# A change to a kernel

A Trainium2 kernel in Tile. Each change is traced through the code before it is run; then its result is given, and at the end why.

## The inputs

From the reference program:

~~~python
D_MODEL = 1024
BATCH = 1
SEQ = 1024
DEPTH = 1
CONV_WIDTH = D_MODEL
CONV_K = 3
HEAD_DIM = 64
N_Q_HEADS = 8
N_KV_HEADS = 2
GQA_GROUP = N_Q_HEADS // N_KV_HEADS
WINDOW = 128
BLOCK = WINDOW
ROPE_THETA = 10000.0
Q_WIDTH = N_Q_HEADS * HEAD_DIM
KV_WIDTH = N_KV_HEADS * HEAD_DIM
D_FF = 2816
FFN_CONV_K = 3
EPS = 1e-5
IN_SIZES = (CONV_WIDTH, CONV_WIDTH, CONV_WIDTH, Q_WIDTH, KV_WIDTH, KV_WIDTH, D_MODEL, D_MODEL)
IN_WIDTH = sum(IN_SIZES)
IN_SPLITS = tuple(int(c) for c in np.cumsum(IN_SIZES)[:-1])
kernel_name = "hybrid_shortconv_swa_sinks_convffn"
_drawn_inputs = setup_inputs
def setup_inputs(seed: int = 0) -> dict:
    key = jax.random.key(seed)
    ks = jax.random.split(key, 20)
    f32 = jnp.float32
    def nrm(k, shape, scale):
        return jax.random.normal(k, shape, f32) * scale
    x = jax.random.normal(ks[0], (BATCH, SEQ, D_MODEL), f32)
    positions = jnp.broadcast_to(jnp.arange(SEQ, dtype=jnp.int32), (BATCH, SEQ))
    return {
        "x": x,
        "positions": positions,
        "norm_mix_w": 1.0 + nrm(ks[1], (DEPTH, D_MODEL), 0.02),
        "w_in": nrm(ks[2], (DEPTH, D_MODEL, IN_WIDTH), D_MODEL ** -0.5),
        "b_in": nrm(ks[3], (DEPTH, IN_WIDTH), 0.02),
        "conv_mix_w": nrm(ks[4], (DEPTH, CONV_K, CONV_WIDTH), CONV_K ** -0.5),
        "w_conv_out": nrm(ks[5], (DEPTH, CONV_WIDTH, D_MODEL), CONV_WIDTH ** -0.5),
        "w_attn_out": nrm(ks[6], (DEPTH, Q_WIDTH, D_MODEL), Q_WIDTH ** -0.5),
        "b_attn_out": nrm(ks[7], (DEPTH, D_MODEL), 0.02),
        "sinks": nrm(ks[8], (DEPTH, N_Q_HEADS), 1.0),
        "w_mix_out": nrm(ks[9], (DEPTH, D_MODEL, D_MODEL), D_MODEL ** -0.5),
        "norm_ffn_w": 1.0 + nrm(ks[10], (DEPTH, D_MODEL), 0.02),
        "w_ffn_up": nrm(ks[11], (DEPTH, D_MODEL, 2 * D_FF), D_MODEL ** -0.5),
        "ffn_conv_w": nrm(ks[12], (DEPTH, FFN_CONV_K, D_FF), FFN_CONV_K ** -0.5),
        "ffn_conv_b": nrm(ks[13], (DEPTH, D_FF), 0.02),
        "w_ffn_down": nrm(ks[14], (DEPTH, D_FF, D_MODEL), D_FF ** -0.5),
        "norm_final_w": 1.0 + nrm(ks[15], (D_MODEL,), 0.02),
    }
def setup_inputs(seed=0):
    import zlib
    import numpy as np
    out = dict(_drawn_inputs(seed))
    spreads = {}
    factors = {'norm_mix_w': 2.783,
     'b_attn_out': 44.096,
     'sinks': 64.0,
     'norm_ffn_w': 12.652,
     'ffn_conv_b': 17.574,
     'norm_final_w': 8.172,
     'b_in': 3.464}
    for name, (base, spread) in spreads.items():
        noise = np.random.default_rng([zlib.crc32(name.encode()), seed]).standard_normal(out[name].shape)
        drawn = base * np.exp(spread * noise) if base else spread * noise
        out[name] = __import__('jax').numpy.asarray(drawn.astype(out[name].dtype))
    for name, factor in factors.items():
        out[name] = (out[name] * factor).astype(out[name].dtype)
    return out
~~~

## The kernel

This version passes the check below.

~~~python
from contextlib import ExitStack
import numpy as np
import concourse.bass as bass
import concourse.tile as tile
from concourse import mybir
from concourse._compat import with_exitstack
F32 = mybir.dt.float32
F32R = mybir.dt.float32r
I32 = mybir.dt.int32
AF = mybir.ActivationFunctionType
ALU = mybir.AluOpType
P = 128
D = 1024
T = 1024
KC = D // P
NT = T // P
DFF = 2816
NF = DFF // P
NG = NF // 2
HD = 64
WIN = 128
EPS = 1e-5
N_ACT = 16
N_TMP = 2
N_WARM = (16, 2, 5)
SCALE = HD ** -0.5
MAGIC = 12582912.0
TWO_PI = 6.283185307179586
NEG = -3.0e38
COL_BIN = 0
COL_CW = COL_BIN + 46
COL_BAO = COL_CW + 24
COL_FW = COL_BAO + 8
COL_FB = COL_FW + 3 * NF
COL_SINK = COL_FB + NF
N_COL = COL_SINK + 8
CST_ID = 0
CST_FREQ = 128
CST_MASK = CST_FREQ + 32
N_CST = CST_MASK + 512
U_Q, U_K, U_V = 0, 4, 5
U_C, U_X, U_B = 6, 14, 22
U_GC, U_GA = 30, 38
def pieces_of_inv_two_pi(n):
    from fractions import Fraction
    rest = 1 / (2 * Fraction(314159265358979323846264338327950288419716939937510, 10 ** 50))
    out = []
    for _ in range(n):
        e = 0
        while rest * Fraction(2) ** e < 2 ** 11:
            e += 1
        k = int(rest * Fraction(2) ** e)
        out.append(float(Fraction(k) / Fraction(2) ** e))
        rest -= Fraction(k) / Fraction(2) ** e
    return out
@with_exitstack
def hybrid_kernel(ctx, tc, x, pos, cst, pcol, norms, w_in, w_ao, w_co, w_mix, w_up, w_down, out):
    nc = tc.nc
    const = ctx.enter_context(tc.tile_pool(name="const", bufs=1))
    big = ctx.enter_context(tc.tile_pool(name="big", bufs=1))
    midp = ctx.enter_context(tc.tile_pool(name="midp", bufs=2))
    actp = ctx.enter_context(tc.tile_pool(name="actp", bufs=N_ACT))
    tmpp = ctx.enter_context(tc.tile_pool(name="tmpp", bufs=N_TMP))
    rawp = ctx.enter_context(tc.tile_pool(name="rawp", bufs=2))
    wp = ctx.enter_context(tc.tile_pool(name="wp", bufs=3))
    small = ctx.enter_context(tc.tile_pool(name="small", bufs=3))
    psum = ctx.enter_context(tc.tile_pool(name="psum", bufs=4, space=bass.MemoryType.PSUM))
    def act(name, dt=F32, shape=(P, T)):
        return actp.tile(list(shape), dt, name=name, tag="act")
    def tmp(name, dt=F32, shape=(P, T)):
        return tmpp.tile(list(shape), dt, name=name, tag="tmp")
    def mid(name, dt=F32, shape=(P, 4, T)):
        return midp.tile(list(shape), dt, name=name, tag="mid")
    def ps(name, shape=(P, T)):
        return psum.tile(list(shape), F32, name=name, tag="mm")
    cst_sb = const.tile([P, N_CST], F32, name="cst_sb")
    pcol_sb = const.tile([P, N_COL], F32, name="pcol_sb")
    ident = cst_sb[:, CST_ID:CST_ID + P]
    masks = [cst_sb[:, CST_MASK + 256 * i:CST_MASK + 256 * (i + 1)] for i in range(2)]
    eps = const.tile([P, 1], F32, name="eps")
    def pc(i):
        return pcol_sb[:, i:i + 1]
    def norm_weights(i):
        wb = act(f"nw{i}")
        tc.keep_in_program_order(nc.scalar.dma_start(wb, norms[i:i + 1, :].broadcast_to([P, D])))
        return wb
    def load_unit(src, name):
        raw = rawp.tile([P, 1024], F32, name=f"raw_{name}", tag="raw")
        nc.sync.dma_start(raw, src)
        return raw
    def split_unit(raw, name, spare=False, eng=None):
        if spare:
            hi, lo = act(f"wh_{name}", F32R), act(f"wl_{name}", F32R)
        else:
            hl = wp.tile([P, 2, 1024], F32R, name=f"w_{name}", tag="w")
            hi, lo = hl[:, 0], hl[:, 1]
        split(raw, hi, lo, eng)
        return hi, lo
    def unit(src, name, spare=False):
        return split_unit(load_unit(src, name), name, spare)
    def split(src, hi, lo, eng=None):
        first = nc.scalar.copy(hi, src)
        (eng or nc.vector).tensor_sub(lo, src, hi.bitcast(F32))
        return first
    def mm3(dst, ah, al, bh, bl, first, last):
        nc.tensor.matmul(dst, ah, bh, start=first, stop=False)
        nc.tensor.matmul(dst, ah, bl, start=False, stop=False)
        nc.tensor.matmul(dst, al, bh, start=False, stop=last)
    def rstd_of(sums, name):
        st = small.tile([P, 6], F32, name=f"st_{name}", tag="st")
        if len(sums) > 1:
            nc.vector.tensor_add(st[:, 0:1], sums[0], sums[1])
            sums = [st[:, 0:1]]
        nc.scalar.activation(st[:, 2:3], sums[0], AF.Sqrt, bias=eps, scale=1.0 / D)
        nc.vector.tensor_scalar(st[:, 1:2], sums[0], 1.0 / D, EPS, op0=ALU.mult, op1=ALU.add)
        nc.vector.reciprocal(st[:, 3:4], st[:, 2:3])
        nc.vector.scalar_tensor_tensor(st[:, 4:5], st[:, 3:4], st[:, 1:2], st[:, 3:4], op0=ALU.mult, op1=ALU.mult)
        nc.vector.tensor_scalar(st[:, 4:5], st[:, 4:5], -0.5, 1.5, op0=ALU.mult, op1=ALU.add)
        nc.vector.tensor_mul(st[:, 5:6], st[:, 3:4], st[:, 4:5])
        return st[:, 5:6]
    def square_sum(xt, junk, name):
        ss = small.tile([P, 1], F32, name=f"ss_{name}", tag="ss", bufs=4)
        nc.scalar.activation(junk, xt, AF.Square, accum_out=ss)
        return ss
    def norm_rows(xt, wb, name):
        y = act(f"y_{name}")
        r = rstd_of([square_sum(xt, y, name)], name)
        nc.vector.scalar_tensor_tensor(y, xt, r, wb, op0=ALU.mult, op1=ALU.mult)
        return y
    turned = {}
    def norm_cols(y, u, t, name, step=None):
        if step is not True:
            tp = turned[name] = ps(f"tp_{name}", (P, KC, P))
            for kc in range(KC):
                nc.tensor.transpose(tp[:, kc], y[:, kc * P:(kc + 1) * P], ident)
        if step is not False:
            cols = slice(t * P, (t + 1) * P)
            split(turned[name], u[:, 0, :, cols], u[:, 1, :, cols])
    def gemm_part(acc, w, u, cols, kcs=range(KC)):
        for kc in kcs:
            f = slice(kc * P, (kc + 1) * P)
            mm3(acc[:, cols], w[0][:, f], w[1][:, f], u[:, 0, kc, cols], u[:, 1, kc, cols], kc == 0, kc == KC - 1)
    halves = [slice(h * 512, (h + 1) * 512) for h in range(2)]
    def gemm_feat(w, u, name):
        acc = ps(f"ps_{name}")
        for cols in halves:
            gemm_part(acc, w, u, cols)
        return acc
    def rope_angles():
        v = nc.vector
        c = pieces_of_inv_two_pi(5)
        rt = mid("rt")
        cost, sint = [rt[:, i].rearrange("p (t a b f) -> p t a b f", t=NT, a=2, b=2) for i in range(2)]
        ang, rr, f, acc, a1, ri = [rt[:, 2 + i // 4, (i % 4) * 256:(i % 4 + 1) * 256].rearrange("p (t f) -> p t f", t=NT) for i in range(6)]
        a1r, ri, a2 = a1.bitcast(F32R), ri.bitcast(I32), ang
        yield v.tensor_copy(posf, posi)
        yield v.tensor_mul(ang, posf.unsqueeze(2).broadcast_to([P, NT, 32]),
                           cst_sb[:, CST_FREQ:CST_FREQ + 32].unsqueeze(1).broadcast_to([P, NT, 32]))
        yield v.tensor_copy(a1r, ang)
        yield v.tensor_sub(ang, ang, a1)
        yield v.tensor_scalar_mul(f, a1, c[0])
        yield v.tensor_copy(ri, f)
        yield v.tensor_copy(rr, ri)
        yield v.tensor_sub(acc, f, rr)
        v = nc.gpsimd
        for a, ci in ((a2, c[0]), (a1, c[1]), (a2, c[1]), (a1, c[2])):
            yield v.tensor_scalar_mul(f, a, ci)
            yield v.tensor_scalar_add(rr, f, MAGIC)
            yield v.tensor_scalar_sub(rr, rr, MAGIC)
            yield v.tensor_sub(f, f, rr)
            yield v.tensor_add(acc, acc, f)
        v = nc.vector
        for a, ci in ((a2, c[2]), (a1, c[3]), (a2, c[3]), (a1, c[4])):
            yield v.scalar_tensor_tensor(acc, a, ci, acc, op0=ALU.mult, op1=ALU.add)
        yield v.tensor_scalar_add(f, acc, MAGIC)
        yield v.tensor_scalar_sub(f, f, MAGIC)
        yield v.tensor_sub(ang, acc, f)
        yield v.tensor_scalar_add(acc, acc, 0.25)
        yield v.tensor_scalar_add(f, acc, MAGIC)
        yield v.tensor_scalar_sub(f, f, MAGIC)
        yield v.tensor_sub(rr, acc, f)
        for i in range(2):
            for dst, src, sign in ((cost, rr, 1), (sint, ang, 2 * i - 1)):
                nc.scalar.activation(dst[:, :, :, i], src.unsqueeze(2).broadcast_to([P, NT, 2, 32]), AF.Sin, scale=sign * TWO_PI)
        tables.extend([cost, sint])
    def turn_on(n=99):
        for _ in zip(range(n), angles):
            pass
    def rope_table(src, name):
        tp = ps(f"tp_{name}", (P, NT, P))
        for t in range(NT):
            nc.tensor.transpose(tp[:, t], src[:, t].rearrange("p a b f -> p (a b f)"), ident)
        dst = act(name)
        nc.scalar.copy(dst, tp.rearrange("p t q -> p (t q)"))
        return dst
    posi = const.tile([P, NT], I32, name="posi")
    warm = const.tile([P, 1], F32, name="warm")
    posf = const.tile([P, NT], F32, name="posf")
    u = big.tile([P, 2, KC, T], F32R, name="u1", tag="u")
    tables = []
    angles = rope_angles()
    xts, ys, early, ps_early = {}, {}, {}, {}
    zero = const.tile([P, 512], mybir.dt.bfloat16, name="zero")
    def keep_warm(n):
        z = ps("warm_up", (P, 512))
        for _ in range(n):
            nc.tensor.matmul(z, zero[:, :P], zero, start=True, stop=True)
    def load_x(t):
        xts[t] = act(f"x_{t}")
        nc.sync.dma_start(xts[t], x[t * P:(t + 1) * P, :])
    def rows_of(t):
        ys[t] = norm_rows(xts[t], wb, f"a{t}")
    def cols_of(t, step=None):
        norm_cols(ys[t], u, t, f"a{t}", step)
    def part(name, qt):
        if qt == 0:
            ps_early[name] = ps(f"ps_{name}")
        cols = slice(qt * 256, (qt + 1) * 256)
        for a, b in ((0, 0), (1, 0), (0, 1)):
            for kc in range(KC):
                f = slice(kc * P, (kc + 1) * P)
                nc.tensor.matmul(ps_early[name][:, cols], early[name][a][:, f], u[:, b, kc, cols],
                                 start=(a + b + kc) == 0, stop=b == 1 and kc == KC - 1)
    with tc.manual_schedule(engines={mybir.EngineType.PE, mybir.EngineType.Activation, mybir.EngineType.DVE, mybir.EngineType.SP, mybir.EngineType.Pool}):
        nc.vector.memset(eps, EPS)
        nc.scalar.activation(warm, eps, AF.Sqrt)
        nc.gpsimd.memset(zero, 0.0)
        keep_warm(N_WARM[0])
        load_x(0)
        nc.scalar.dma_start(posi, pos)
        nc.scalar.dma_start(cst_sb[:, CST_FREQ:CST_MASK], cst[:, CST_FREQ:CST_MASK])
        wb = act("nw0")
        nc.sync.dma_start(wb, norms[0:1, :].broadcast_to([P, D]))
        load_x(1)
        nc.sync.dma_start(cst_sb[:, :CST_FREQ], cst[:, :CST_FREQ])
        raw_k = load_unit(w_in[U_K], "k")
        load_x(2)
        load_x(3)
        raw_q0 = load_unit(w_in[U_Q], "q0")
        load_x(4)
        turn_on(2)
        rows_of(0)
        turn_on(1)
        rows_of(1)
        cols_of(0, False)
        keep_warm(N_WARM[1])
        cols_of(0, True)
        early["k"] = split_unit(raw_k, "k", eng=nc.gpsimd)
        turn_on(5)
        cols_of(1)
        keep_warm(N_WARM[2])
        raw_q1 = load_unit(w_in[U_Q + 1], "q1")
        load_x(5)
        load_x(6)
        load_x(7)
        nc.sync.dma_start(pcol_sb, pcol)
        nc.sync.dma_start(cst_sb[:, CST_MASK:], cst[:, CST_MASK:])
        rows_of(2)
        turn_on(20)
        early["q0"] = split_unit(raw_q0, "q0")
        rows_of(3)
        part("k", 0)
        cols_of(2)
        early["q1"] = split_unit(raw_q1, "q1")
        rows_of(4)
        part("q0", 0)
        cols_of(3)
        rows_of(5)
        part("q1", 0)
        part("k", 1)
        cols_of(4)
        rows_of(6)
        part("q0", 1)
        cols_of(5)
        rows_of(7)
        turn_on(4)
        part("q1", 1)
        part("k", 2)
        cols_of(6)
        turn_on(7)
        part("q0", 2)
        cols_of(7)
        turn_on()
        part("q1", 2)
        part("k", 3)
        table_cos = rope_table(tables[0], "cos")
        w_q2 = unit(w_in[U_Q + 2], "q2")
        part("q0", 3)
        table_sin = rope_table(tables[1], "sin")
        part("q1", 3)
    def rope_load(acc, col, name):
        r, sw = act(f"r_{name}"), act(f"sw_{name}")
        nc.scalar.activation(r, acc, AF.Identity, bias=pc(col))
        for b in range(4):
            o = b ^ 1
            nc.gpsimd.dma_start(sw[b * 32:(b + 1) * 32], r[o * 32:(o + 1) * 32])
        return r, sw, name
    def rope(part):
        r, sw, name = part
        q = tmp(f"q_{name}")
        nc.vector.tensor_mul(q, r, cos)
        nc.vector.tensor_mul(sw, sw, sin)
        nc.vector.tensor_add(q, q, sw)
        return q
    own = [slice(0, HD), slice(HD, P)]
    other = [own[1], own[0]]
    qs = [mid(f"qs{g}", F32R) for g in range(2)]
    ks = [act(f"ks{g}", F32R) for g in range(2)]
    kl = act("kl", F32R)
    def rope_keys(part):
        k = rope(part)
        for g in range(2):
            split(k[own[g]], ks[g][own[g]], kl[own[g]])
        for g in range(2):
            nc.vector.tensor_copy(ks[g][other[g]], ks[g][own[g]].bitcast(F32))
    def rope_queries(part, c):
        q = rope(part)
        for g in range(2):
            split(q[own[g]], qs[g][own[g], c], qs[g][other[g], c])
    turn = {"k": rope_load(ps_early["k"], COL_BIN + U_K, "k")}
    for i in range(2):
        turn[i] = rope_load(ps_early[f"q{i}"], COL_BIN + U_Q + i, f"q{i}")
    cos, sin = table_cos, table_sin
    ps_q2 = gemm_feat(w_q2, u, "q2")
    rope_keys(turn["k"])
    turn[2] = rope_load(ps_q2, COL_BIN + U_Q + 2, "q2")
    for i in range(2):
        rope_queries(turn[i], i)
    turn[3] = rope_load(gemm_feat(unit(w_in[U_Q + 3], "q3"), u, "q3"), COL_BIN + U_Q + 3, "q3")
    for i in range(2, 4):
        rope_queries(turn[i], i)
    pv = gemm_feat(unit(w_in[U_V], "v"), u, "v")
    vraw = act("vraw")
    nc.scalar.activation(vraw, pv, AF.Identity, bias=pc(COL_BIN + U_V))
    steps = [(n, g) for n in range(NT) for g in range(2)]
    fillers = [(U_GA + j, act) for j in range(8)] + [(U_C, tmp), (U_X, None)]
    filled = [None] * len(fillers)
    w_fill, ps_fill = {}, {}
    def fill_split(f, raw):
        w_fill[f] = split_unit(raw, f"fill{f}")
    def fill_part(f, h, kcs):
        if h == 0 and kcs[0] == 0:
            ps_fill[f] = ps(f"ps_fill{f}")
        gemm_part(ps_fill[f], w_fill[f], u, halves[h], kcs)
    def fill_evict(f):
        col, alloc = fillers[f]
        filled[f] = alloc(f"fill{f}")
        return nc.scalar.activation(filled[f], ps_fill[f], AF.Identity, bias=pc(COL_BIN + col))
    class Step:
        def __init__(self, i):
            self.n, self.g = steps[i]
            self.name = f"{self.n}{self.g}"
            self.queries = slice(self.n * P, (self.n + 1) * P)
        def scores(self):
            rows, g = own[self.g], self.g
            w0 = max(0, self.n - 1) * P
            kc = slice(w0, w0 + 256)
            self.s = ps(f"s{self.name}", (P, 4, 256))
            for c in range(4):
                nc.tensor.matmul(self.s[:, c], qs[g][:, c, self.queries], ks[g][:, kc], start=True, stop=False)
                nc.tensor.matmul(self.s[:, c], qs[g][rows, c, self.queries], kl[rows, kc], start=False, stop=True)
        def maxima(self):
            self.p = tmp(f"p{self.name}", F32, (P, 4, 256))
            self.st = st = small.tile([P, 5, 4], F32, name=f"sm{self.name}", tag="sm")
            for c in range(4):
                nc.vector.tensor_tensor_reduce(
                    out=self.p[:, c], in0=self.s[:, c], in1=masks[0 if self.n == 0 else 1], scale=SCALE,
                    scalar=pc(COL_SINK + 4 * self.g + c), op0=ALU.add, op1=ALU.max, accum_out=st[:, 0, c:c + 1])
            nc.vector.tensor_scalar_mul(st[:, 1], st[:, 0], -1.0)
            nc.vector.tensor_add(st[:, 3], st[:, 1], pcol_sb[:, COL_SINK + 4 * self.g:COL_SINK + 4 * self.g + 4])
        def exps(self):
            p, st = self.p, self.st
            for c in range(4):
                nc.scalar.activation(p[:, c], p[:, c], AF.Exp, bias=st[:, 1, c:c + 1], accum_out=st[:, 2, c:c + 1])
            nc.scalar.activation(st[:, 4], st[:, 3], AF.Exp)
        def norms(self):
            p, st = self.p, self.st
            nc.vector.tensor_add(st[:, 2], st[:, 2], st[:, 4])
            nc.vector.reciprocal(st[:, 3], st[:, 2])
            nc.vector.tensor_mul(p, p, st[:, 3].unsqueeze(2).broadcast_to([P, 4, 256]))
        def turn(self):
            self.pt = pt = ps(f"pt{self.name}", (P, 2, 4, P))
            for k2 in range(2):
                for c in range(4):
                    nc.tensor.transpose(pt[:, k2, c], self.p[:, c, k2 * P:(k2 + 1) * P], ident)
        def split(self):
            self.hl = [act(f"p{x}{self.name}", F32R, (P, 2, 4, P)) for x in "hl"]
            split(self.pt, *self.hl)
        def values(self):
            n0 = max(0, self.n - 1)
            self.o = ps(f"o{self.name}", (P, 4, P))
            for i in range(4):
                nc.tensor.matmul(self.o, vs[self.g][:, n0 + i // 2], self.hl[i % 2][:, i // 2], start=i == 0, stop=i == 3)
        def rest(self):
            self.os = act(f"os{self.name}", F32, (P, 4, P))
            r = other[self.g]
            return nc.scalar.copy(self.os[r], self.o[r])
        def total(self):
            r = own[self.g]
            nc.vector.tensor_add(self.os[r], self.o[r], self.os[other[self.g]])
        def store(self):
            r = own[self.g]
            return split(self.os[r], qs[0][r, :, self.queries], qs[1][r, :, self.queries])
    for f in range(2):
        fill_split(f, load_unit(w_in[U_GA + f], f"fill{f}"))
    fill_part(0, 0, range(KC))
    fill_part(0, 1, range(KC))
    tv = ps("tv", (P, NT, P))
    for t in range(NT):
        nc.tensor.transpose(tv[:, t], vraw[:, t * P:(t + 1) * P], ident)
    vs = [act(f"vs{g}", F32R, (P, NT, P)) for g in range(2)]
    for g in range(2):
        split(tv[:, :, own[g]], vs[g][:, :, own[g]], vs[g][:, :, other[g]])
    tc.keep_in_program_order(nc.scalar.activation(warm, eps, AF.Exp))
    raws = {}
    with tc.manual_schedule(engines={mybir.EngineType.PE, mybir.EngineType.Activation, mybir.EngineType.DVE}):
        st = [Step(i) for i in range(len(steps))]
        fill_part(1, 0, range(KC))
        st[0].scores()
        fill_evict(0)
        st[0].maxima()
        fill_part(1, 1, range(KC))
        st[0].exps()
        st[0].norms()
        fill_split(2, load_unit(w_in[U_GA + 2], "fill2"))
        for i, step in enumerate(st):
            nxt = st[i + 1] if i + 1 < len(st) else None
            prev = st[i - 1] if i else None
            f, h = 2 + i // 2, i % 2
            if h == 0 and f + 1 < len(fillers):
                raws[f + 1] = load_unit(w_in[fillers[f + 1][0]], f"fill{f + 1}")
            if nxt:
                nxt.scores()
            if h == 0:
                fill_evict(f - 1)
            if prev:
                prev.rest()
            step.turn()
            if nxt:
                nxt.maxima()
            if prev:
                prev.total()
            step.split()
            if nxt:
                nxt.exps()
            fill_part(f, h, range(KC))
            if nxt is st[-1]:
                nxt.norms()
            if prev:
                prev.store()
            if nxt and nxt is not st[-1]:
                nxt.norms()
            if f + 1 in raws and h == 1:
                fill_split(f + 1, raws[f + 1])
            if i == len(st) - 3:
                raw_ao = [load_unit(w_ao[q], f"ao{q}") for q in range(2)]
            if i == len(st) - 1:
                wa = [split_unit(raw_ao[0], "ao0")]
            step.values()
        st[-1].rest()
        st[-1].total()
        after_attention = st[-1].store().ins
        wa.append(split_unit(raw_ao[1], "ao1"))
    gas = filled[:8]
    def conv_c(i):
        c = tmp(f"c{i}")
        nc.scalar.activation(c, gemm_feat(unit(w_in[U_C + i], f"c{i}"), u, f"c{i}"), AF.Identity, bias=pc(COL_BIN + U_C + i))
        return c
    def conv_x(i, c, px=None):
        if px is None:
            px = gemm_feat(unit(w_in[U_X + i], f"x{i}"), u, f"x{i}")
        nc.vector.scalar_tensor_tensor(c, px, pc(COL_BIN + U_X + i), c, op0=ALU.add, op1=ALU.mult)
        t = tmp(f"cv{i}")
        nc.vector.tensor_scalar_mul(t, c, pc(COL_CW + 2 * 8 + i))
        nc.vector.scalar_tensor_tensor(t[:, 1:], c[:, :-1], pc(COL_CW + 8 + i), t[:, 1:], op0=ALU.mult, op1=ALU.add)
        nc.vector.scalar_tensor_tensor(t[:, 2:], c[:, :-2], pc(COL_CW + i), t[:, 2:], op0=ALU.mult, op1=ALU.add)
        return t
    def conv_b(i, t, z):
        pb = gemm_feat(unit(w_in[U_B + i], f"b{i}"), u, f"b{i}")
        nc.vector.scalar_tensor_tensor(t, pb, pc(COL_BIN + U_B + i), t, op0=ALU.add, op1=ALU.mult)
        split(t, z[:, i % 2, 0], z[:, i % 2, 1])
    t_0 = conv_x(0, filled[8], ps_fill[9])
    ms = gas
    for q in range(4):
        if q > 1:
            wa.append(unit(w_ao[q], f"ao{q}"))
        for jj in range(2):
            j = 2 * q + jj
            with tc.issue_after(after_attention):
                nc.scalar.activation(gas[j], gas[j], AF.Sigmoid)
            ya = ps(f"ya{j}")
            for cols in halves:
                for c in range(4):
                    f = slice((jj * 4 + c) * P, (jj * 4 + c + 1) * P)
                    mm3(ya[:, cols], wa[q][0][:, f], wa[q][1][:, f], qs[0][:, c, cols], qs[1][:, c, cols], c == 0, c == 3)
            nc.vector.scalar_tensor_tensor(ms[j], ya, pc(COL_BAO + j), gas[j], op0=ALU.add, op1=ALU.mult)
    ycs = [None] * 8
    zs = [None] * 4
    def conv_out(gr, hc):
        wc = unit(w_co[gr, hc], f"co{gr}{hc}")
        z = zs[gr]
        for jj in range(4):
            j = 4 * hc + jj
            yp = ps(f"yp{gr}{j}")
            for cols in halves:
                for k2 in range(2):
                    f = slice(k2 * 512 + jj * P, k2 * 512 + (jj + 1) * P)
                    mm3(yp[:, cols], wc[0][:, f], wc[1][:, f], z[:, k2, 0, cols], z[:, k2, 1, cols], k2 == 0, k2 == 1)
            if gr == 0:
                ycs[j] = act(f"yc{j}")
                nc.vector.tensor_copy(ycs[j], yp)
            else:
                nc.vector.tensor_add(ycs[j], yp, ycs[j])
    for gr in range(4):
        z = zs[gr] = mid(f"z{gr}", F32R, (P, 2, 2, T))
        if gr == 0:
            t = t_0
        else:
            c = conv_c(2 * gr)
            conv_out(gr - 1, 0)
            t = conv_x(2 * gr, c)
            conv_out(gr - 1, 1)
        conv_b(2 * gr, t, z)
        c = conv_c(2 * gr + 1)
        t = conv_x(2 * gr + 1, c)
        conv_b(2 * gr + 1, t, z)
    merged = []
    def gate_conv(j):
        gs = tmp(f"gc{j}")
        nc.scalar.activation(gs, gemm_feat(unit(w_in[U_GC + j], f"gc{j}"), u, f"gc{j}"), AF.Sigmoid, bias=pc(COL_BIN + U_GC + j))
        return gs
    def merge(j, gs):
        nc.vector.tensor_mul(gs, gs, ycs[j])
        nc.vector.tensor_add(gs, gs, ms[j])
        hi, lo = act(f"mh{j}", F32R), act(f"ml{j}", F32R)
        split(gs, hi, lo)
        merged.append((hi, lo))
    def token_tile(pairs, wts, t, name):
        yp = ps(f"{name}_{t}")
        tok = slice(t * P, (t + 1) * P)
        for hc in range(2):
            dst = yp[:, hc * 512:(hc + 1) * 512]
            for k, (hi, lo) in enumerate(pairs):
                wh, wl = wts[k // 2][hc]
                f = slice((k % 2) * 512, (k % 2 + 1) * 512)
                mm3(dst, hi[:, tok], lo[:, tok], wh[:, f], wl[:, f], k == 0, k == len(pairs) - 1)
        return yp
    def token_weights(w, gr, name, spare=False):
        return [unit(w[gr, hc], f"{name}{gr}{hc}", spare) for hc in range(2)]
    x1 = [None] * NT
    def add_first(t, yp):
        if t % 4 == 0:
            x1m = mid(f"x1_{t // 4}")
            for i in range(4):
                x1[t + i] = x1m[:, i]
        xr = tmp(f"xr{t}")
        tc.keep_in_program_order(nc.sync.dma_start(xr, x[t * P:(t + 1) * P, :]))
        nc.vector.tensor_add(x1[t], yp, xr)
    def add_next(t, yp):
        nc.vector.tensor_add(x1[t], yp, x1[t])
    def token_group(pairs, w, gr, name, add):
        wts = [token_weights(w, gr, name)]
        for t in range(NT):
            add(t, token_tile(pairs, wts, t, f"{name}p{gr}"))
    gs = gate_conv(0)
    conv_out(3, 0)
    gs1 = gate_conv(1)
    conv_out(3, 1)
    merge(0, gs)
    merge(1, gs1)
    for j in range(2, 4):
        merge(j, gate_conv(j))
    token_group(merged[0:2], w_mix, 0, "mx", add_first)
    for j in range(4, 6):
        merge(j, gate_conv(j))
    for j in range(6, 8):
        merge(j, gate_conv(j))
    tc.keep_in_program_order(nc.scalar.activation(warm, eps, AF.Sqrt))
    token_group(merged[2:4], w_mix, 1, "mx", add_next)
    wb = norm_weights(1)
    u2 = big.tile([P, 2, KC, T], F32R, name="u2", tag="u")
    wts = [token_weights(w_mix, 2, "mx", True), token_weights(w_mix, 3, "mx")]
    w_up0 = unit(w_up[0], "up0")
    for t in range(NT):
        add_next(t, token_tile(merged[4:8], wts, t, "mxp2"))
        ys[t] = norm_rows(x1[t], wb, f"b{t}")
        if t > 1:
            norm_cols(ys[t - 2], u2, t - 2, f"b{t - 2}")
    ps_up0, ps_ug0 = ps("ps_up0"), ps("ps_ug0")
    gemm_part(ps_up0, w_up0, u2, halves[0])
    norm_cols(ys[6], u2, 6, "b6")
    w_ug0 = unit(w_up[1], "ug0")
    gemm_part(ps_ug0, w_ug0, u2, halves[0], range(0, 4))
    norm_cols(ys[7], u2, 7, "b7")
    gemm_part(ps_ug0, w_ug0, u2, halves[0], range(4, 8))
    gemm_part(ps_up0, w_up0, u2, halves[1])
    gemm_part(ps_ug0, w_ug0, u2, halves[1])
    def conv_silu(i, pa):
        t = tmp(f"fa{i}")
        nc.scalar.activation(t, pa, AF.Identity, bias=pc(COL_FB + i), scale=pc(COL_FW + 2 * NF + i))
        nc.vector.scalar_tensor_tensor(t[:, 1:], pa[:, :-1], pc(COL_FW + NF + i), t[:, 1:], op0=ALU.mult, op1=ALU.add)
        nc.vector.scalar_tensor_tensor(t[:, 2:], pa[:, :-2], pc(COL_FW + i), t[:, 2:], op0=ALU.mult, op1=ALU.add)
        nc.scalar.activation(t, t, AF.Silu)
        return t
    def gate_up(i, t, pg=None):
        if pg is None:
            pg = gemm_feat(unit(w_up[2 * i + 1], f"ug{i}"), u2, f"ug{i}")
        nc.vector.tensor_mul(t, pg, t)
        hi, lo = act(f"hh{i}", F32R), act(f"hl{i}", F32R)
        split(t, hi, lo)
        return hi, lo
    def up(i):
        return gemm_feat(unit(w_up[2 * i], f"up{i}"), u2, f"up{i}")
    hs = [None] * NF
    for gr in range(NG):
        a = conv_silu(2 * gr, ps_up0 if gr == 0 else up(2 * gr))
        if 0 < gr < NG - 1:
            token_group(hs[2 * gr - 2:2 * gr], w_down, gr - 1, "dn", add_next)
        hs[2 * gr] = gate_up(2 * gr, a, ps_ug0 if gr == 0 else None)
        a = conv_silu(2 * gr + 1, up(2 * gr + 1))
        if gr == NG - 1:
            w_ug = unit(w_up[2 * NF - 1], f"ug{NF - 1}")
            wts = [token_weights(w_down, NG - 2, "dn", True)]
            wb = norm_weights(2)
            hs[NF - 1] = gate_up(NF - 1, a, gemm_feat(w_ug, u2, f"ug{NF - 1}"))
        else:
            hs[2 * gr + 1] = gate_up(2 * gr + 1, a)
    wts.append(token_weights(w_down, NG - 1, "dn"))
    squares = act("squares")
    for t in range(NT):
        rows = slice(t * P, (t + 1) * P)
        last = t == NT - 1
        pieces = [slice(0, 512), slice(512, 768), slice(768, D)] if last else [slice(0, D)]
        y = act(f"y_f{t}")
        yp = None if last else token_tile(hs[NF - 4:], wts, t, "dnp")
        sums = []
        for i, cols in enumerate(pieces):
            if last:
                yp = ps(f"dnp_{t}{i}", (P, cols.stop - cols.start))
                for k, (hi, lo) in enumerate(hs[NF - 4:]):
                    wh, wl = wts[k // 2][cols.start // 512]
                    f = slice((k % 2) * 512 + cols.start % 512, (k % 2) * 512 + (cols.stop - 1) % 512 + 1)
                    mm3(yp, hi[:, rows], lo[:, rows], wh[:, f], wl[:, f], k == 0, k == 3)
            nc.vector.tensor_add(x1[t][:, cols], yp, x1[t][:, cols])
            sums.append(square_sum(x1[t][:, cols], squares[:, cols], f"f{t}{i}"))
            if i == 1:
                nc.vector.tensor_add(sums[0], sums[0], sums.pop())
            nc.vector.tensor_mul(y[:, cols], x1[t][:, cols], wb[:, cols])
        r = rstd_of(sums, f"f{t}")
        if last:
            nc.scalar.mul(y[:, halves[0]], y[:, halves[0]], r)
            nc.sync.dma_start(out[rows, halves[0]], y[:, halves[0]])
            nc.vector.tensor_scalar_mul(y[:, halves[1]], y[:, halves[1]], r)
            nc.scalar.dma_start(out[rows, halves[1]], y[:, halves[1]])
        else:
            nc.scalar.mul(y, y, r)
            nc.sync.dma_start(out[rows, :], y)
def _units_of_columns(w, starts):
    cols = np.concatenate([np.asarray(s) for s in starts])
    v = w[:, cols].reshape(KC, P, len(starts), P)
    return np.ascontiguousarray(v.transpose(2, 1, 0, 3)).reshape(len(starts), P, KC * P)
def _units_of_row_pairs(w):
    n = w.shape[0] // (2 * P)
    v = w.reshape(n, 2, P, 2, 512)
    return np.ascontiguousarray(v.transpose(0, 3, 2, 1, 4)).reshape(n, 2, P, 1024)
def _layout(x, positions, norm_mix_w, w_in, b_in, conv_mix_w, w_conv_out, w_attn_out, b_attn_out, sinks,
            w_mix_out, norm_ffn_w, w_ffn_up, ffn_conv_w, ffn_conv_b, w_ffn_down, norm_final_w):
    a = np.arange
    q0, k0 = 3 * D, 3 * D + 512
    starts = [np.concatenate([q0 + c * HD + a(HD), q0 + (4 + c) * HD + a(HD)]) for c in range(4)]
    starts += [k0 + a(P), k0 + P + a(P)]
    for base in (D, 2 * D, 0, k0 + 2 * P, k0 + 2 * P + D):
        starts += [base + j * P + a(P) for j in range(8)]
    win = _units_of_columns(w_in[0], starts)
    rows = np.concatenate([np.concatenate([c * HD + a(HD), (4 + c) * HD + a(HD)]) for c in range(4)])
    wao = w_attn_out[0][rows].reshape(4, P, 4, 2, P).transpose(2, 1, 3, 0, 4)
    ups = []
    for i in range(NF):
        ups += [i * P + a(P), DFF + i * P + a(P)]
    cols = [
        b_in[0][np.stack(starts, 1)],
        conv_mix_w[0].reshape(3 * 8, P).T,
        b_attn_out[0].reshape(8, P).T,
        ffn_conv_w[0].reshape(3 * NF, P).T,
        ffn_conv_b[0].reshape(NF, P).T,
        np.broadcast_to(sinks[0][None, :], (P, 8)),
    ]
    cst = np.zeros((P, N_CST), np.float32)
    cst[:, CST_ID:CST_ID + P] = np.eye(P, dtype=np.float32)
    q, k = a(P)[:, None], a(256)[None, :]
    cst[:, CST_MASK:CST_MASK + 256] = np.where(k <= q, 0.0, NEG)
    rel = q + P - k
    cst[:, CST_MASK + 256:CST_MASK + 512] = np.where((rel >= 0) & (rel < WIN), 0.0, NEG)
    expo = -(2.0 * a(32)) / HD
    cst[:, CST_FREQ:CST_FREQ + 32] = np.power(10000.0, expo).astype(np.float32)
    return {
        "x": x[0],
        "pos": positions.reshape(NT, P).T,
        "cst": cst,
        "pcol": np.concatenate(cols, axis=1),
        "norms": np.stack([norm_mix_w[0], norm_ffn_w[0], norm_final_w]),
        "w_in": win,
        "w_ao": wao.reshape(4, P, 1024),
        "w_co": _units_of_row_pairs(w_conv_out[0]),
        "w_mix": _units_of_row_pairs(w_mix_out[0]),
        "w_up": _units_of_columns(w_ffn_up[0], ups),
        "w_down": _units_of_row_pairs(w_ffn_down[0]),
    }
def kernel(**inputs):
    import concourse.bacc as _bacc
    from concourse.bass_utils import run_bass_kernel_spmd as _run
    laid = _layout(**{n: np.asarray(v) for n, v in inputs.items()})
    nc = _bacc.Bacc("TRN2", target_bir_lowering=False, num_devices=1)
    arrays, args = {}, []
    for name, v in laid.items():
        v = np.ascontiguousarray(v)
        arrays[f"in_{name}"] = v
        args.append(nc.dram_tensor(f"in_{name}", v.shape, mybir.dt.from_np(v.dtype), kind="ExternalInput").ap())
    args.append(nc.dram_tensor("out_0", (T, D), F32, kind="ExternalOutput").ap())
    with tile.TileContext(nc, schedule_with_timeline_sim=True) as tc:
        hybrid_kernel(tc, *args)
    r = _run(nc, [arrays], core_ids=[0])
    return np.asarray(r.results[0]["out_0"]).reshape(1, T, D)
~~~

## The check

Each version is built for the chip and then run in the instruction-level simulator with its race detector on. The run must end, and the outputs must be finite and agree with the reference within bounds. A version can fail by a data race, a semaphore race, a deadlock, NaN or inf, wrong values, a read of memory that it has not written, or a refusal by the build. The simulator fills memory that was never written with NaN and refuses most reads of bytes that still belong to an earlier tile. Tile gives a tile its slot at its first write; tiles of one tag take their slots in the order in which the code first writes them, while other ready work may be reordered; a deadlock over slots is found when the kernel is built.

## Change 1, to the kernel above

~~~diff
--- before.py
+++ after.py
@@ -57,14 +57,15 @@
 def hybrid_kernel(ctx, tc, x, pos, cst, pcol, norms, w_in, w_ao, w_co, w_mix, w_up, w_down, out):
     nc = tc.nc
     const = ctx.enter_context(tc.tile_pool(name="const", bufs=1))
-    big = ctx.enter_context(tc.tile_pool(name="big", bufs=1))
-    midp = ctx.enter_context(tc.tile_pool(name="midp", bufs=2))
+    small = ctx.enter_context(tc.tile_pool(name="small", bufs=3))
     actp = ctx.enter_context(tc.tile_pool(name="actp", bufs=N_ACT))
     tmpp = ctx.enter_context(tc.tile_pool(name="tmpp", bufs=N_TMP))
     rawp = ctx.enter_context(tc.tile_pool(name="rawp", bufs=2))
-    wp = ctx.enter_context(tc.tile_pool(name="wp", bufs=3))
-    small = ctx.enter_context(tc.tile_pool(name="small", bufs=3))
     psum = ctx.enter_context(tc.tile_pool(name="psum", bufs=4, space=bass.MemoryType.PSUM))
+    dram = ctx.enter_context(tc.tile_pool(name="dram", bufs=1, space=bass.MemoryType.DRAM))
+    midp = tc.alloc_tile_pool(name="midp", bufs=2)
+    wp = tc.alloc_tile_pool(name="wp", bufs=3)
+    big = tc.alloc_tile_pool(name="big", bufs=1, side="right")
     def act(name, dt=F32, shape=(P, T)):
         return actp.tile(list(shape), dt, name=name, tag="act")
     def tmp(name, dt=F32, shape=(P, T)):
@@ -578,76 +579,209 @@
     tc.keep_in_program_order(nc.scalar.activation(warm, eps, AF.Sqrt))
     token_group(merged[2:4], w_mix, 1, "mx", add_next)
     wb = norm_weights(1)
-    u2 = big.tile([P, 2, KC, T], F32R, name="u2", tag="u")
+    big.release()
+    blka = tc.alloc_tile_pool(name="blka", bufs=8, side="right", reuse_waits="tile")
+    xsp = dram.tile([NT, P, D], F32, name="xsp")
+    hsp = dram.tile([NF, P, T], F32, name="hsp")
+    def blk(pool, name, dt=F32R, shape=(P, 4, 512)):
+        return pool.tile(list(shape), dt, name=name, tag="blk")
+    uf = {}
+    bs = {}
+    def rows2(t):
+        ys[t] = norm_rows(x1[t], wb, f"b{t}")
+        nc.gpsimd.dma_start(xsp[t], x1[t])
+    def cols2(t):
+        th, cols = t // 4, slice(t % 4 * P, (t % 4 + 1) * P)
+        tp = ps(f"tp_b{t}", (P, KC, P))
+        for kc in range(KC):
+            nc.tensor.transpose(tp[:, kc], ys[t][:, kc * P:(kc + 1) * P], ident)
+        for kh in range(2):
+            if (kh, th) not in uf:
+                uf[kh, th] = blk(blka, f"uf{kh}{th}", F32)
+            nc.scalar.copy(uf[kh, th][:, :, cols], tp[:, kh * 4:(kh + 1) * 4])
+    def parts_of(pool, key, name):
+        if key not in bs:
+            bs[key] = blk(pool, f"b{name}h"), blk(pool, f"b{name}l")
+        return bs[key]
+    def block_parts(pool, key, src, cols, name):
+        hi, lo = parts_of(pool, key, name)
+        split(src, hi[:, :, cols], lo[:, :, cols])
+    whole = slice(0, 512)
     wts = [token_weights(w_mix, 2, "mx", True), token_weights(w_mix, 3, "mx")]
-    w_up0 = unit(w_up[0], "up0")
+    raws_up, parts_up, sums_up = {}, {}, {}
+    where = {1: 0, 2: 1, 4: 2}
+    def load_up(p):
+        pools = (rawp, "raw") if p == 0 else (actp, "act")
+        raws_up[p] = [pools[0].tile([P, 2, 512], F32, name=f"ru{p}{i}", tag=pools[1]) for i in range(2)]
+        for i in range(2):
+            nc.sync.dma_start(raws_up[p][i], w_up[p, i])
+    def block_of(p, i):
+        return raws_up[p][i // 2][:, i % 2]
+    def sum_up(p, j, eng):
+        if p not in sums_up:
+            sums_up[p] = [act(f"su{p}{i}", F32, (P, 2, 512)) for i in range(2)] if p == 0 else blk(blkb, f"su{p}", F32)
+        st = sum_of(p)
+        a, b = {1: (block_of(p, 3), block_of(p, 2)), 2: (st[0], block_of(p, 0)),
+                3: (block_of(p, 0), block_of(p, 3)), 4: (st[1], block_of(p, 1))}[j]
+        eng.tensor_add(st[j - 1], a, b)
+    def sum_of(p):
+        t = sums_up[p]
+        return [t[i // 2][:, i % 2] if p == 0 else t[:, i] for i in range(4)]
+    def prep_up(p, q, eng=None):
+        eng = eng or nc.vector
+        for j in {6: (1, 2), 7: (3,), 3: (4,)}.get(q, ()):
+            sum_up(p, j, eng)
+        src = block_of(p, where[q]) if q in where else sum_of(p)[{5: 0, 6: 1, 7: 2, 3: 3}[q]]
+        t = parts_up[p, q] = act(f"pu{p}{q}", F32R, (P, 2, 512))
+        split(src, t[:, 0], t[:, 1])
+    pz, pxy, tabs = {}, {}, {}
+    factor = {1: "11", 2: "21", 3: "22", 4: "t4", 5: "t1", 6: "t2", 7: "t3"}
+    def bank(p, q):
+        if q in (1, 2, 6):
+            if p not in pz:
+                pz[p] = ps(f"pz{p}", (P, 2, 512))
+            return pz[p][:, 0 if q < 6 else 1]
+        if p not in pxy:
+            pxy[p] = ps(f"pxy{p}", (P, 2, 512))
+        return pxy[p][:, 0 if q in (7, 4) else 1]
+    def product(p, q):
+        dst, w, (bh, bl) = bank(p, q), parts_up[p, q], bs[factor[q]]
+        more = q in (2, 4, 3)
+        for kc in range(4):
+            f = slice(kc * P, (kc + 1) * P)
+            first, last = kc == 0 and not more, kc == 3
+            for i, (a, b) in enumerate(((w[:, 0, f], bh), (w[:, 0, f], bl), (w[:, 1, f], bh))):
+                nc.tensor.matmul(dst, a, b[:, kc], start=first and i == 0, stop=last and i == 2, skip_group_check=more)
+    def after(p, q):
+        v = nc.vector
+        if q == 1:
+            tabs[p] = act(f"uv{p}", F32, (P, 2, 512)), rawp.tile([P, T], F32, name=f"ga{p}", tag="raw"), tmp(f"gt{p}")
+            nc.scalar.copy(tabs[p][0][:, 0], pz[p][:, 0])
+            return
+        uv, a, t = tabs[p]
+        if q == 6:
+            v.tensor_sub(uv[:, 0], pz[p][:, 1], uv[:, 0])
+        elif q == 7:
+            v.tensor_add(uv[:, 1], pxy[p][:, 0], uv[:, 0])
+        elif q == 5:
+            v.tensor_sub(a[:, 512:], uv[:, 1], pxy[p][:, 1])
+        elif q == 4:
+            v.tensor_add(a[:, :512], pxy[p][:, 0], uv[:, 0])
+            nc.scalar.activation(t, a, AF.Identity, bias=pc(COL_FB + p), scale=pc(COL_FW + 2 * NF + p))
+            v.scalar_tensor_tensor(t[:, 1:], a[:, :-1], pc(COL_FW + NF + p), t[:, 1:], op0=ALU.mult, op1=ALU.add)
+            v.scalar_tensor_tensor(t[:, 2:], a[:, :-2], pc(COL_FW + p), t[:, 2:], op0=ALU.mult, op1=ALU.add)
+            nc.scalar.activation(t, t, AF.Silu)
+        elif q == 3:
+            v.tensor_sub(uv[:, 0], pxy[p][:, 1], uv[:, 0])
+            v.tensor_mul(t[:, :512], pz[p][:, 0], t[:, :512])
+            v.tensor_mul(t[:, 512:], uv[:, 0], t[:, 512:])
+            nc.gpsimd.dma_start(hsp[p], t)
     for t in range(NT):
         add_next(t, token_tile(merged[4:8], wts, t, "mxp2"))
-        ys[t] = norm_rows(x1[t], wb, f"b{t}")
+        rows2(t)
         if t > 1:
-            norm_cols(ys[t - 2], u2, t - 2, f"b{t - 2}")
-    ps_up0, ps_ug0 = ps("ps_up0"), ps("ps_ug0")
-    gemm_part(ps_up0, w_up0, u2, halves[0])
-    norm_cols(ys[6], u2, 6, "b6")
-    w_ug0 = unit(w_up[1], "ug0")
-    gemm_part(ps_ug0, w_ug0, u2, halves[0], range(0, 4))
-    norm_cols(ys[7], u2, 7, "b7")
-    gemm_part(ps_ug0, w_ug0, u2, halves[0], range(4, 8))
-    gemm_part(ps_up0, w_up0, u2, halves[1])
-    gemm_part(ps_ug0, w_ug0, u2, halves[1])
-    def conv_silu(i, pa):
-        t = tmp(f"fa{i}")
-        nc.scalar.activation(t, pa, AF.Identity, bias=pc(COL_FB + i), scale=pc(COL_FW + 2 * NF + i))
-        nc.vector.scalar_tensor_tensor(t[:, 1:], pa[:, :-1], pc(COL_FW + NF + i), t[:, 1:], op0=ALU.mult, op1=ALU.add)
-        nc.vector.scalar_tensor_tensor(t[:, 2:], pa[:, :-2], pc(COL_FW + i), t[:, 2:], op0=ALU.mult, op1=ALU.add)
-        nc.scalar.activation(t, t, AF.Silu)
-        return t
-    def gate_up(i, t, pg=None):
-        if pg is None:
-            pg = gemm_feat(unit(w_up[2 * i + 1], f"ug{i}"), u2, f"ug{i}")
-        nc.vector.tensor_mul(t, pg, t)
-        hi, lo = act(f"hh{i}", F32R), act(f"hl{i}", F32R)
-        split(t, hi, lo)
-        return hi, lo
-    def up(i):
-        return gemm_feat(unit(w_up[2 * i], f"up{i}"), u2, f"up{i}")
-    hs = [None] * NF
-    for gr in range(NG):
-        a = conv_silu(2 * gr, ps_up0 if gr == 0 else up(2 * gr))
-        if 0 < gr < NG - 1:
-            token_group(hs[2 * gr - 2:2 * gr], w_down, gr - 1, "dn", add_next)
-        hs[2 * gr] = gate_up(2 * gr, a, ps_ug0 if gr == 0 else None)
-        a = conv_silu(2 * gr + 1, up(2 * gr + 1))
-        if gr == NG - 1:
-            w_ug = unit(w_up[2 * NF - 1], f"ug{NF - 1}")
-            wts = [token_weights(w_down, NG - 2, "dn", True)]
-            wb = norm_weights(2)
-            hs[NF - 1] = gate_up(NF - 1, a, gemm_feat(w_ug, u2, f"ug{NF - 1}"))
-        else:
-            hs[2 * gr + 1] = gate_up(2 * gr + 1, a)
-    wts.append(token_weights(w_down, NG - 1, "dn"))
+            cols2(t - 2)
+        if t == 4:
+            load_up(0)
+        if t == 6:
+            for kh, key in ((0, "11"), (1, "21")):
+                block_parts(blka, key, uf[kh, 0], whole, key)
+            prep_up(0, 1)
+            prep_up(0, 2)
+    wp.release()
+    midp.release()
+    blkb = tc.alloc_tile_pool(name="blkb", bufs=7, reuse_waits="tile")
+    tn = {}
+    def token_sums(h, eng):
+        c = slice(h * 256, (h + 1) * 256)
+        b11, b12, b21, b22 = [uf[k][:, :, c] for k in ((0, 0), (0, 1), (1, 0), (1, 1))]
+        tn[1, h] = tmp(f"tn1{h}", F32, (P, 4, 256))
+        tn[3, h] = act(f"tn3{h}", F32, (P, 4, 256))
+        eng.tensor_sub(tn[1, h], b11, b12)
+        yield block_parts(blkb, "t1", tn[1, h], c, "t1")
+        eng.tensor_add(tn[1, h], tn[1, h], b22)
+        yield block_parts(blkb, "t2", tn[1, h], c, "t2")
+        eng.tensor_sub(tn[3, h], b12, b22)
+        yield block_parts(blkb, "t3", tn[3, h], c, "t3")
+        yield eng.tensor_sub(tn[1, h], b21, tn[1, h])
+    g0, g1 = token_sums(0, nc.gpsimd), token_sums(1, nc.vector)
+    product(0, 1)
+    after(0, 1)
+    load_up(1)
+    cols2(6)
+    product(0, 2)
+    next(g0)
+    cols2(7)
+    prep_up(1, 1)
+    prep_up(1, 2)
+    product(1, 1)
+    after(1, 1)
+    next(g1)
+    next(g0)
+    next(g1)
+    prep_up(0, 6, nc.gpsimd)
+    product(1, 2)
+    load_up(2)
+    prep_up(1, 6, nc.gpsimd)
+    next(g0)
+    next(g1)
+    prep_up(0, 7)
+    prep_up(1, 7)
+    prep_up(0, 5)
+    prep_up(1, 5)
+    block_parts(blka, "22", uf[1, 1], whole, "22")
+    next(g0)
+    next(g1)
+    for h in range(2):
+        block_parts(blka, "t4", tn[1, h], slice(h * 256, (h + 1) * 256), "t4")
+    LEAD = 6
+    order = [(p, q) for q in (6, 7, 5, 4, 3) for p in range(2)]
+    order += [(p, q) for p in range(2, NF) for q in (1, 6, 7, 5, 4, 2, 3)]
+    made = set(parts_up)
+    with tc.manual_schedule(engines={mybir.EngineType.PE, mybir.EngineType.Activation, mybir.EngineType.DVE, mybir.EngineType.SP}):
+        for n, (p, q) in enumerate(order):
+            product(p, q)
+            if n:
+                after(*order[n - 1])
+            if n + LEAD < len(order):
+                p2, q2 = order[n + LEAD]
+                if q2 == 1 and p2 > 2:
+                    pass
+                if q2 == 7 and p2 + 1 < NF and p2 + 1 not in raws_up:
+                    load_up(p2 + 1)
+                if (p2, q2) not in made:
+                    prep_up(p2, q2)
+        after(*order[-1])
+    wb = norm_weights(2)
     squares = act("squares")
-    for t in range(NT):
+    KEEP = 5
+    def down_parts(c, half):
+        raw = act(f"rd{half}{c}")
+        nc.sync.dma_start(raw, w_down[c])
+        w = blk(blka, f"wd{half}{c}", F32R, (P, 2, T))
+        split(raw, w[:, 0], w[:, 1])
+        hr = rawp.tile([P, 512], F32, name=f"hr{half}{c}", tag="raw")
+        nc.sync.dma_start(hr, hsp[c, :, half * 512:(half + 1) * 512])
+        h = act(f"hp{half}{c}", F32R, (P, 2, 512))
+        split(hr, h[:, 0], h[:, 1])
+        return h, w
+    def down_products(yp, i, c, hc, part):
+        h, w = part
+        tok = slice(i * P, (i + 1) * P)
+        mm3(yp[:, hc * 512:(hc + 1) * 512], h[:, 0, tok], h[:, 1, tok], w[:, 0, hc * 512:(hc + 1) * 512],
+            w[:, 1, hc * 512:(hc + 1) * 512], c == 0, c == NF - 1)
+    def finish(t, yp, pieces, products):
         rows = slice(t * P, (t + 1) * P)
-        last = t == NT - 1
-        pieces = [slice(0, 512), slice(512, 768), slice(768, D)] if last else [slice(0, D)]
-        y = act(f"y_f{t}")
-        yp = None if last else token_tile(hs[NF - 4:], wts, t, "dnp")
+        xt, y = tmp(f"xt{t}"), act(f"y_f{t}")
+        nc.sync.dma_start(xt, xsp[t])
         sums = []
         for i, cols in enumerate(pieces):
-            if last:
-                yp = ps(f"dnp_{t}{i}", (P, cols.stop - cols.start))
-                for k, (hi, lo) in enumerate(hs[NF - 4:]):
-                    wh, wl = wts[k // 2][cols.start // 512]
-                    f = slice((k % 2) * 512 + cols.start % 512, (k % 2) * 512 + (cols.stop - 1) % 512 + 1)
-                    mm3(yp, hi[:, rows], lo[:, rows], wh[:, f], wl[:, f], k == 0, k == 3)
-            nc.vector.tensor_add(x1[t][:, cols], yp, x1[t][:, cols])
-            sums.append(square_sum(x1[t][:, cols], squares[:, cols], f"f{t}{i}"))
-            if i == 1:
-                nc.vector.tensor_add(sums[0], sums[0], sums.pop())
-            nc.vector.tensor_mul(y[:, cols], x1[t][:, cols], wb[:, cols])
+            products(cols)
+            nc.vector.tensor_add(xt[:, cols], yp[:, cols], xt[:, cols])
+            sums.append(square_sum(xt[:, cols], squares[:, cols], f"f{t}{i}"))
+            nc.vector.tensor_mul(y[:, cols], xt[:, cols], wb[:, cols])
         r = rstd_of(sums, f"f{t}")
-        if last:
+        if t == NT - 1:
             nc.scalar.mul(y[:, halves[0]], y[:, halves[0]], r)
             nc.sync.dma_start(out[rows, halves[0]], y[:, halves[0]])
             nc.vector.tensor_scalar_mul(y[:, halves[1]], y[:, halves[1]], r)
@@ -655,6 +789,23 @@
         else:
             nc.scalar.mul(y, y, r)
             nc.sync.dma_start(out[rows, :], y)
+    for half in range(2):
+        yps = [ps(f"dnp{half}{i}") for i in range(4)]
+        for c in range(NF - KEEP):
+            part = down_parts(c, half)
+            for i in range(4):
+                for hc in range(2):
+                    down_products(yps[i], i, c, hc, part)
+        kept = [(c, down_parts(c, half)) for c in range(NF - KEEP, NF)]
+        for i in range(4):
+            last = half == 1 and i == 3
+            def products(cols):
+                for hc in range(cols.start // 512, cols.stop // 512):
+                    for c, part in kept:
+                        down_products(yps[i], i, c, hc, part)
+            finish(half * 4 + i, yps[i], halves if last else [slice(0, D)], products)
+    blkb.release()
+    blka.release()
 def _units_of_columns(w, starts):
     cols = np.concatenate([np.asarray(s) for s in starts])
     v = w[:, cols].reshape(KC, P, len(starts), P)
@@ -674,9 +825,8 @@
     win = _units_of_columns(w_in[0], starts)
     rows = np.concatenate([np.concatenate([c * HD + a(HD), (4 + c) * HD + a(HD)]) for c in range(4)])
     wao = w_attn_out[0][rows].reshape(4, P, 4, 2, P).transpose(2, 1, 3, 0, 4)
-    ups = []
-    for i in range(NF):
-        ups += [i * P + a(P), DFF + i * P + a(P)]
+    wu = np.stack([w_ffn_up[0][:, DFF:], w_ffn_up[0][:, :DFF]]).reshape(2, 2, 4, P, NF, P)
+    wu = np.stack([wu[0, 0], wu[0, 1], wu[1, 1], wu[1, 0]]).reshape(2, 2, 4, P, NF, P)
     cols = [
         b_in[0][np.stack(starts, 1)],
         conv_mix_w[0].reshape(3 * 8, P).T,
@@ -703,8 +853,8 @@
         "w_ao": wao.reshape(4, P, 1024),
         "w_co": _units_of_row_pairs(w_conv_out[0]),
         "w_mix": _units_of_row_pairs(w_mix_out[0]),
-        "w_up": _units_of_columns(w_ffn_up[0], ups),
-        "w_down": _units_of_row_pairs(w_ffn_down[0]),
+        "w_up": wu.transpose(4, 0, 3, 1, 2, 5).reshape(NF, 2, P, 2, 512),
+        "w_down": w_ffn_down[0].reshape(NF, P, D),
     }
 def kernel(**inputs):
     import concourse.bacc as _bacc
~~~

### Trace

1. The diff, in order.
- Pools: `midp`, `wp` and `big` become `alloc_tile_pool` pools (`big` on the right), and a DRAM pool is added.
- `u2` goes. `big` is released and `blka` (8 slots) takes its side. `xsp` and `hsp` are spill tiles in DRAM.
- `rows2`/`cols2` build `uf` blocks. `load_up`, `sum_up`, `prep_up`, `product` and `after` form a seven-product 2×2 scheme using tags act, raw, tmp, blk and PSUM mm.
- `wp` and `midp` are released for `blkb` (7 slots). `token_sums` runs as two generators.
- A `manual_schedule` over PE, ACT, DVE and SP walks `order`.
- The down projection runs in two token halves with four PSUM accumulators.
- Host layouts `w_up` and `w_down` change.

2. Space. A blk is 4·512·4 = 8 KiB. `blka` is 64 KiB, and `u1` was 2·8·1024·4 = 64 KiB. `blkb` is 56 KiB, against `midp` 2·16 plus `wp` 3·8 = 56 KiB. Release order is `wp` then `midp`, the reverse of allocation. No growth.

3. Host layout. `wu` is (which, kh, kc, p, i, col) with which 0 = columns `DFF:` (multiplier) and 1 = `:DFF` (conv/silu). The stack orders the blocks A11, A12, A22, A21. The transpose gives [NF, pair, P, 2, 512], matching `w_up[p, i]` into `[P, 2, 512]`, so `block_of` 0..3 are those blocks in that order.

4. Is the algebra right, when every weight sum is a `tensor_add`? S1 = A21+A22, S2 = S1+A11, S3 = A11+A21, S4 = S2+A12. Token terms: t1 = B11−B12, t2 = t1+B22, t3 = B12−B22, t4 = B21−t2. This is the Winograd form with the first weight row negated.
- `uv0 = P6 − P1` is U2.
- `uv1 = P7 + uv0` is U3.
- `a[:,512:] = uv1 − P5` is C22, since P5 carries −T1.
- `a[:,:512] = (P7+P4) + uv0` is C21, since P4 carries −T4.
- `uv0 = (P5+P3) − uv0` is C12, the sign restored.
- `pz[:,0] = P1+P2` is C11.

Signs hold. C2 feeds conv and Silu, C1 multiplies, as before.

5. PSUM flags. `pz` is [P,2,512] fp32, one bank per half. Product 1 starts bank 0; product 2 has `first` False and adds; product 6 starts bank 1. In `pxy`, 7 then 4 share bank 0, and 5 then 3 share bank 1. By the Trainium skill on PSUM, a first matmul clears bits only in its own 2 KiB bank, so no group clears another. Reads between 1 and 2, 7 and 4, 5 and 3 are of finished partial sums in tracked tiles. Each `after` DVE operation has at most one PSUM input.

6. Does `after` read before it is written? Per p ≥ 2 the order is 1, 6, 7, 5, 4, 2, 3. `a[:,512:]` comes at 5, `a[:,:512]` at 4, then the activation reads all of `a`. `t` is whole before q 3 multiplies its halves. For p 0 and 1, products 1 and 2 precede the loop. Order is sound.

7. Token readiness. At t=6, `cols2(0..3)` have filled `uf[0,0]` and `uf[1,0]`, so "11" and "21" are whole. g0 uses tokens 512–767 of the second half, tiles 4 and 5, done by then. g1 uses tiles 6 and 7; its first `next` follows `cols2(7)`. Each generator gets four `next` calls. "22" follows `cols2(7)`.

8. blk slots. `blka`: four uf, then 11h, 11l, 21h, 21l fill 8. 22h and 22l need two: `uf00` ends with the first tn1, `uf01` with tn3, both earlier than "22" in code. t4h and t4l take `uf10` (last read in the fourth `next`) and `uf11`. `blkb`: six parts plus one `su{p}`. `su2` is first written in prep (2,6), index 11, at n=5; `su1`'s last read is prep (1,3), index 9, at n=3. Later trips keep that spacing: prep (2,3) is index 16 and prep (3,6) index 18.

9. act slots before the loop, with 16. Through t there are 8 merged, `nw1` and 4 spare weights = 13, plus up to three y. At t=6: y5, y6, then `pu01` in y4's slot gives 16. Does `pu02` deadlock? It can take the slot of y5's release, from the transposes of `cols2(5)`. Those need tile 7's place in the PSUM tag order, but not y7. This part is not a manual schedule, so token tile 7 and `cols2(5)` are ready work. Tile 7 also frees merged and spare weights, which lets y7 in. No cycle.

10. act just before the manual section: uv0, uv1, ru1 ×2, ru2 ×2, su0 ×2, six pu, tn3 ×2 = 16 even if nothing of tn3 has gone. In the loop, n=0 adds `pu04`; by then tn3's readers lie earlier and its slots return. n=1 adds `pu14` after product (0,6) frees `pu06`. Steady state: two ru pairs, about two uv, up to seven pu, about 13. `load_up(3)` at n=6 comes after the p=0 and p=1 sources have ended. No wait points forward.

11. raw and tmp. `ru00`, `ru01` hold both raw slots; their last read is prep (0,3) at n=2. `ga0` is first written in `after(0,5)` at n=5. tn1 tiles hold tmp until "t4", in front of `gt0` at `after(0,4)`. `gt2` waits for the `hsp[0]` store, issued by the Pool queue, outside the fixed engines.

12. PSUM slots, four: `pz0`, `pz1`, `pxy0`, `pxy1`. `pz2` is needed at n=10 by product (2,1); `after(0,3)` is issued at n=9, so `pz0` returns first. `after(0,3)` returns `pxy0` too, so there is a slot for `pxy2` at n=12. The last trip ends with `after(*order[-1])`.

13. New engine operands. GpSimd does `tensor_sub`/`tensor_add` on SBUF tiles only, legal. Spills use plain DMAs of equal dtype; F32R tiles are filled by split, not by DMA.

14. Down projection. Four `dnp` tiles fill eight banks. c=0 starts each bank, c=21 stops it. Seventeen parts stream, then five are kept: five wd of 8 slots, five hp plus rd, `squares`, `nw2` and y under 16. `finish` calls `products` at once, so the closure sees the current i. `halves` gives hc 0 then 1. `hsp` and `xsp` rows are stored whole before being loaded; both are Tile tiles, so a DMA's wait on the earlier store follows. The skill page on DMA requires the completion semaphore there, and Tile makes it for tracked tiles.

15. Weighing. The riskiest new access is `pu02` as a seventeenth act tile at t=6; step 9 closes it through `add_next(t, token_tile(merged[4:8], wts, t, "mxp2"))` and `cols2(t - 2)`, free to run ahead. The read-back of `hsp` and the pool reuse rest on Tile's tracking. No fault was found, so a pass is forecast.

Verdict before the run: it passes the check (chance of passing: 75 in 100).

### Result

The version passed the check.

## Why change 1 passed

A near version deadlocked:

~~~text
DeadlockException: Deadlock detected!
Tile b22l_5631 (needed by I-5633, InstTensorTensor from kernel.py::104) is waiting for a slot of tag 'blk' of pool 'blka' (bufs=8); all of that tag's slots are held by b11h_5406, b11l_5407, b21h_5410, b21l_5411, b22h_5630, bt4h_5623, bt4l_5624, uf11_5404.
If the tiles on a line above must be live at the same time, raise bufs= for their tag or give some of them another tag.
  line 866, in kernel: with tile.TileContext(nc, schedule_with_timeline_sim=True) as tc:
~~~

From that version to this one (the hunks that bear on the fault; 2 others are left out):

~~~diff
--- before.py
+++ after.py
@@ -701,12 +704,11 @@
         eng.tensor_sub(tn[3, h], b12, b22)
         yield block_parts(blkb, "t3", tn[3, h], c, "t3")
-        eng.tensor_sub(tn[1, h], b21, tn[1, h])
-        yield block_parts(blka, "t4", tn[1, h], c, "t4")
+        yield eng.tensor_sub(tn[1, h], b21, tn[1, h])
     g0, g1 = token_sums(0, nc.gpsimd), token_sums(1, nc.vector)
     product(0, 1)
+    after(0, 1)
+    load_up(1)
+    cols2(6)
     product(0, 2)
-    load_up(1)
-    after(0, 1)
-    cols2(6)
     next(g0)
     cols2(7)
@@ -728,7 +730,9 @@
     prep_up(0, 5)
     prep_up(1, 5)
+    block_parts(blka, "22", uf[1, 1], whole, "22")
     next(g0)
     next(g1)
-    block_parts(blka, "22", uf[1, 1], whole, "22")
+    for h in range(2):
+        block_parts(blka, "t4", tn[1, h], slice(h * 256, (h + 1) * 256), "t4")
     LEAD = 6
     order = [(p, q) for q in (6, 7, 5, 4, 3) for p in range(2)]
~~~

The place that could break most easily is the eight-slot tag `blk` of `blka`. Four `uf` tiles and `11`, `21` (hi and lo) fill it, so the four tiles of `22` and `t4` must take the slots that the `uf` tiles give up.

In this version `block_parts(blka, "22", uf[1, 1], whole, "22")` comes before the last `next(g0)`. `uf00` and `uf01` have had their last reads earlier in the code, at the `tn1` and `tn3` subtractions, so `b22h` and `b22l` get those slots. Only then do `t4`'s two tiles follow, in the loop `for h in range(2)`. They take `uf10`, last read by `eng.tensor_sub(tn[1, h], b21, tn[1, h])`, and `uf11`, last read by the split of `22`.

In the near version `t4` was written inside the generator, before `22`. It took the two early slots, and `b22h` took `uf10`'s. The message lists the rest: `b22l` waits, and `uf11` still holds a slot. The waiting instruction I-5633 is the `tensor_sub(lo, src, hi.bitcast(F32))` of `split`, whose `src` is `uf11` itself, so the slot could never come free.

The rule, from the check text and the message: a tag's tiles take slots in the written order of their first writes.

The trace in hindsight. Step 8 decided it: it gives `22` the slots of `uf00` and `uf01`, and `t4` those of `uf10` and `uf11`, which is the order that the near version lacked. Step 15 names `pu02` as the riskiest access instead; that doubt, closed in step 9, is settled by the build. The result also settles the slot counts of steps 10 to 12 in the build, and the algebra of step 4 in the simulator; the chip is not run.

To carry over. When tiles of one full tag are split from an older tile of the same tag, check that each new tile's slot comes from a tile whose last read lies earlier, and never from the source that its own first write still reads.
